# Causal mask of the attention scores moved from VectorE to an accumulating TensorE matmul, with all first-half probability evacuations given to VectorE

A Trainium2 kernel in raw Bass, reviewed for correctness before it was run.

## The reference

~~~python
import jax
import jax.numpy as jnp
from jax import lax
import numpy as np
D_MODEL = 1024
BATCH = 1
SEQ = 1024
DEPTH = 1
NORM_EPS = 1e-6
RWKV_HEAD = 64
RWKV_HEADS = 8
RWKV_DIM = RWKV_HEADS * RWKV_HEAD
DECAY_LORA = 64
ICLR_LORA = 64
GATE_LORA = 160
GN_EPS = 64e-5
MLA_HEADS = 8
Q_LORA = 256
KV_LORA = 128
NOPE_DIM = 64
ROPE_DIM = 32
V_DIM = 64
ROPE_THETA = 10000.0
Q_BLOCK = 128
D_FF = 4 * D_MODEL
RWKV_SIZES = (RWKV_DIM, RWKV_DIM, RWKV_DIM, DECAY_LORA, ICLR_LORA, GATE_LORA)
RWKV_COLS = 3 * RWKV_DIM + DECAY_LORA + ICLR_LORA + GATE_LORA
IN_SIZES = (RWKV_COLS, Q_LORA, KV_LORA, ROPE_DIM, D_MODEL, D_MODEL)
IN_COLS = RWKV_COLS + Q_LORA + KV_LORA + ROPE_DIM + 2 * D_MODEL
kernel_name = 'hybrid_rwkv7_mla_gated_block'
def _split(z, sizes):
    idx = []
    acc = 0
    for s in sizes[:-1]:
        acc += s
        idx.append(acc)
    return jnp.split(z, idx, axis=-1)
def rms_norm(x, g, eps=NORM_EPS):
    xf = x.astype(jnp.float32)
    y = xf * lax.rsqrt(jnp.mean(xf * xf, axis=-1, keepdims=True) + eps)
    return (y * g.astype(jnp.float32)).astype(x.dtype)
def token_shift(z, mu):
    prev = jnp.pad(z, ((0, 0), (1, 0), (0, 0)))[:, :-1]
    return z + (prev - z) * mu
def apply_rope(x, cos, sin):
    half = x.shape[-1] // 2
    x1, x2 = x[..., :half], x[..., half:]
    return jnp.concatenate([x1 * cos - x2 * sin, x2 * cos + x1 * sin], axis=-1)
def rwkv7_scan(r, decay, k, v, a, b):
    def step(state, inp):
        r_t, w_t, k_t, v_t, a_t, b_t = inp
        sa = jnp.einsum('bhvk,bhk->bhv', state, a_t)
        state = (state * w_t[:, :, None, :] + sa[..., None] * b_t[:, :, None, :]
                 + v_t[..., None] * k_t[:, :, None, :])
        y_t = jnp.einsum('bhvk,bhk->bhv', state, r_t)
        return state, y_t
    B, S, H, N = r.shape
    xs = tuple(jnp.moveaxis(t, 1, 0) for t in (r, decay, k, v, a, b))
    s0 = jnp.zeros((B, H, N, N), jnp.float32)
    _, ys = lax.scan(step, s0, xs)
    return jnp.moveaxis(ys, 0, 1)
def rwkv7_branch(zr, zk, zv, zw, za, zg, w0, w_up, a0, a_up, g_up, k_k, k_a, r_k,
                 ln_w, ln_b, w_o):
    f32 = jnp.float32
    B, S, _ = zr.shape
    heads = lambda t: t.reshape(B, S, RWKV_HEADS, RWKV_HEAD)
    w_pre = (w0 + jnp.tanh(zw) @ w_up).astype(f32)
    decay = jnp.exp(-jnp.exp(-jax.nn.softplus(-w_pre) - 0.5))
    a = jax.nn.sigmoid((a0 + za @ a_up).astype(f32))
    g = jax.nn.sigmoid(zg) @ g_up
    kk = heads((zk * k_k).astype(f32))
    kk = kk / jnp.maximum(jnp.linalg.norm(kk, axis=-1, keepdims=True), 1e-12)
    k = zk.astype(f32) * (1.0 + (a - 1.0) * k_a.astype(f32))
    r = heads(zr.astype(f32))
    k = heads(k)
    v = heads(zv.astype(f32))
    a = heads(a)
    y = rwkv7_scan(r, heads(decay), k, v, -kk, kk * a)
    mean = jnp.mean(y, axis=-1, keepdims=True)
    var = jnp.mean(jnp.square(y - mean), axis=-1, keepdims=True)
    y = (y - mean) * lax.rsqrt(var + GN_EPS)
    y = y.reshape(B, S, RWKV_DIM) * ln_w.astype(f32) + ln_b.astype(f32)
    bonus = jnp.sum(r * k * r_k.astype(f32), axis=-1, keepdims=True) * v
    y = (y + bonus.reshape(B, S, RWKV_DIM)) * g.astype(f32)
    return y.astype(zr.dtype) @ w_o
def mla_branch(c_q, c_kv, k_rope, cos, sin, q_norm, w_uq, kv_norm, w_ukv, w_o):
    B, S, _ = c_q.shape
    q = (rms_norm(c_q, q_norm) @ w_uq).reshape(B, S, MLA_HEADS, NOPE_DIM + ROPE_DIM)
    q_nope = q[..., :NOPE_DIM]
    q_rope = apply_rope(q[..., NOPE_DIM:], cos[:, :, None, :], sin[:, :, None, :])
    kv = (rms_norm(c_kv, kv_norm) @ w_ukv).reshape(B, S, MLA_HEADS, NOPE_DIM + V_DIM)
    k_nope = kv[..., :NOPE_DIM]
    v = kv[..., NOPE_DIM:]
    k_rope = apply_rope(k_rope, cos, sin)
    nb = S // Q_BLOCK
    qn_blocks = q_nope.reshape(B, nb, Q_BLOCK, MLA_HEADS, NOPE_DIM).transpose(1, 0, 3, 2, 4)
    qr_blocks = q_rope.reshape(B, nb, Q_BLOCK, MLA_HEADS, ROPE_DIM).transpose(1, 0, 3, 2, 4)
    kn = k_nope.transpose(0, 2, 1, 3)
    vh = v.transpose(0, 2, 1, 3)
    key_idx = jnp.arange(S)
    scale = (NOPE_DIM + ROPE_DIM) ** -0.5
    neg = jnp.finfo(jnp.float32).min
    def attend(args):
        qn_b, qr_b, blk = args
        s = (jnp.einsum('bhqd,bhkd->bhqk', qn_b, kn)
             + jnp.einsum('bhqr,bkr->bhqk', qr_b, k_rope))
        s = s.astype(jnp.float32) * scale
        q_idx = blk * Q_BLOCK + jnp.arange(Q_BLOCK)
        s = jnp.where(key_idx[None, :] <= q_idx[:, None], s, neg)
        p = jax.nn.softmax(s, axis=-1)
        return jnp.einsum('bhqk,bhkd->bhqd', p.astype(vh.dtype), vh)
    o = lax.map(attend, (qn_blocks, qr_blocks, jnp.arange(nb)))
    o = o.transpose(1, 0, 3, 2, 4).reshape(B, S, MLA_HEADS * V_DIM)
    return o @ w_o
def setup_inputs(seed: int = 0) -> dict:
    key = jax.random.key(seed)
    ks = jax.random.split(key, 32)
    f32 = jnp.float32
    L = DEPTH
    def nrm(k, shape, scale):
        return jax.random.normal(k, shape, f32) * scale
    def gain(k, shape):
        return 1.0 + 0.05 * jax.random.normal(k, shape, f32)
    return {
        'x': jax.random.normal(ks[0], (BATCH, SEQ, D_MODEL), f32),
        'positions': jnp.broadcast_to(jnp.arange(SEQ, dtype=jnp.int32)[None, :], (BATCH, SEQ)),
        'norm_mix': gain(ks[1], (L, D_MODEL)),
        'w_in': nrm(ks[2], (L, D_MODEL, IN_COLS), D_MODEL ** -0.5),
        'mu_shift': jax.random.uniform(ks[3], (L, RWKV_COLS), f32, 0.0, 1.0),
        'w0': jax.random.uniform(ks[4], (L, RWKV_DIM), f32, -6.0, 1.0),
        'w_up': nrm(ks[5], (L, DECAY_LORA, RWKV_DIM), 0.5 * DECAY_LORA ** -0.5),
        'a0': nrm(ks[6], (L, RWKV_DIM), 0.5),
        'a_up': nrm(ks[7], (L, ICLR_LORA, RWKV_DIM), 0.5 * ICLR_LORA ** -0.5),
        'g_up': nrm(ks[8], (L, GATE_LORA, RWKV_DIM), GATE_LORA ** -0.5),
        'k_k': 0.85 + 0.05 * jax.random.normal(ks[9], (L, RWKV_DIM), f32),
        'k_a': gain(ks[10], (L, RWKV_DIM)),
        'r_k': nrm(ks[11], (L, RWKV_HEADS, RWKV_HEAD), 0.1),
        'ln_w': gain(ks[12], (L, RWKV_DIM)),
        'ln_b': nrm(ks[13], (L, RWKV_DIM), 0.02),
        'w_o_rwkv': nrm(ks[14], (L, RWKV_DIM, D_MODEL), RWKV_DIM ** -0.5),
        'q_norm': gain(ks[15], (L, Q_LORA)),
        'w_uq': nrm(ks[16], (L, Q_LORA, MLA_HEADS * (NOPE_DIM + ROPE_DIM)), Q_LORA ** -0.5),
        'kv_norm': gain(ks[17], (L, KV_LORA)),
        'w_ukv': nrm(ks[18], (L, KV_LORA, MLA_HEADS * (NOPE_DIM + V_DIM)), KV_LORA ** -0.5),
        'w_o_mla': nrm(ks[19], (L, MLA_HEADS * V_DIM, D_MODEL), (MLA_HEADS * V_DIM) ** -0.5),
        'w_out': nrm(ks[20], (L, D_MODEL, D_MODEL), D_MODEL ** -0.5),
        'norm_ffn': gain(ks[21], (L, D_MODEL)),
        'w_ff_up': nrm(ks[22], (L, D_MODEL, D_FF), D_MODEL ** -0.5),
        'w_ff_down': nrm(ks[23], (L, D_FF, D_MODEL), D_FF ** -0.5),
        'norm_final': gain(ks[24], (D_MODEL,)),
    }
def reference(x, positions, norm_mix, w_in, mu_shift, w0, w_up, a0, a_up, g_up, k_k, k_a,
              r_k, ln_w, ln_b, w_o_rwkv, q_norm, w_uq, kv_norm, w_ukv, w_o_mla, w_out,
              norm_ffn, w_ff_up, w_ff_down, norm_final):
    half = ROPE_DIM // 2
    inv_freq = 1.0 / (ROPE_THETA ** (jnp.arange(half, dtype=jnp.float32) * (2.0 / ROPE_DIM)))
    ang = positions.astype(jnp.float32)[..., None] * inv_freq
    cos = jnp.cos(ang).astype(x.dtype)
    sin = jnp.sin(ang).astype(x.dtype)
    h = x
    for l in range(DEPTH):
        u = rms_norm(h, norm_mix[l])
        proj = u @ w_in[l]
        z_rwkv, c_q, c_kv, k_rope, gate_a, gate_b = _split(proj, IN_SIZES)
        z_rwkv = token_shift(z_rwkv, mu_shift[l])
        zr, zk, zv, zw, za, zg = _split(z_rwkv, RWKV_SIZES)
        y_a = rwkv7_branch(zr, zk, zv, zw, za, zg, w0[l], w_up[l], a0[l], a_up[l], g_up[l],
                           k_k[l], k_a[l], r_k[l], ln_w[l], ln_b[l], w_o_rwkv[l])
        y_b = mla_branch(c_q, c_kv, k_rope, cos, sin, q_norm[l], w_uq[l], kv_norm[l],
                         w_ukv[l], w_o_mla[l])
        merged = jax.nn.sigmoid(gate_a) * y_a + jax.nn.sigmoid(gate_b) * y_b
        h = h + merged @ w_out[l]
        f = rms_norm(h, norm_ffn[l]) @ w_ff_up[l]
        h = h + jnp.square(jax.nn.relu(f)) @ w_ff_down[l]
    return rms_norm(h, norm_final)
_drawn_inputs = setup_inputs
def setup_inputs(seed=0):
    import zlib
    import numpy as np
    out = dict(_drawn_inputs(seed))
    spreads = {}
    factors = {'w_up': 7.22,
     'k_k': 29.616,
     'k_a': 3.076,
     'ln_w': 17.054,
     'ln_b': 40.959,
     'q_norm': 8.0,
     'kv_norm': 8.0,
     'norm_ffn': 3.563,
     'r_k': 3.512}
    for name, (base, spread) in spreads.items():
        noise = np.random.default_rng([zlib.crc32(name.encode()), seed]).standard_normal(out[name].shape)
        drawn = base * np.exp(spread * noise) if base else spread * noise
        out[name] = jnp.asarray(drawn.astype(out[name].dtype))
    for name, factor in factors.items():
        out[name] = (out[name] * factor).astype(out[name].dtype)
    return out
~~~

## The kernel before

This version passed the check below.

Parts that the change does not touch are left out, as marked.

~~~python
import numpy as np
import concourse.bass as bass
from concourse import mybir
from contextlib import ExitStack
F32, F32R, I32 = mybir.dt.float32, mybir.dt.float32r, mybir.dt.int32
ALU = mybir.AluOpType
ACT = mybir.ActivationFunctionType
AXX = mybir.AxisListType.X
P = 128
T, D, FF = 1024, 1024, 4096
NT, KD, NF = T // P, D // P, FF // P
HALF = 512
NH = 8
RH = 64
RD = NH * RH
RC = RD // P
LORA_G = 160
RWKV_COLS = 3 * RD + 64 + 64 + LORA_G
NRC = -(-RWKV_COLS // P)
QL, KVL, ROPE, NOPE, VD = 256, 128, 32, 64, 64
CC = QL + KVL + ROPE
QH = NOPE + ROPE
GATE0 = RWKV_COLS + CC
CH = 64
NC = T // CH
BL = 32
NG = FF // (2 * P)
GC = 2 * D // P
G0 = NRC
DECAY = float(np.exp(-0.5))
NORM_EPS, GN_EPS = 1e-6, 64e-5
SM_SCALE = float(QH) ** -0.5
NEG = -3.0e38
KB = 256
VROWS = [("norm_mix", KD, P), ("norm_ffn", KD, P), ("mu", RWKV_COLS // P, P), ("mu_tail", 1, RWKV_COLS % P),
         ("w0", RC, P), ("a0", RC, P), ("k_k", RC, P), ("k_a", RC, P), ("r_k", RC, P),
         ("q_norm", QL // P, P), ("kv_norm", 1, P)]
VAT, _n = {}, 0
for _name, _rows, _w in VROWS:
    VAT[_name] = _n
    _n += _rows
NV = _n
WINDOWS = [("z", 12), ("z", 0), ("z", 4), ("z", 8), ("z", 13), ("z", 1), ("z", 5), ("z", 9), ("g", 2),
           ("z", 2), ("z", 6), ("z", 10), ("g", 3), ("z", 3), ("z", 7), ("z", 11), ("g", 4), ("g", 5),
           ("z", 14)] + [("g", q) for q in range(6, GC) if q != KD]
NW = len(WINDOWS)
INV_ROUNDS = (0, 9, 14, 18, 22, BL - 1)
INV_FIRST = 20
def r_window(c):
    return WINDOWS.index(("z", c))
def shifted(w):
    return sum(kind == "z" for kind, _ in WINDOWS[:w + 1])
def stored_gates(w):
    return sum(kind == "g" for kind, _ in WINDOWS[w % 2:w + 1:2])
TAIL = WINDOWS.index(("z", NRC - 1))
TW, TQ = RWKV_COLS % P, T // 4
TAIL_STORES = P // TW
C_FIRST = 3
def stored_late(w):
    return sum(2 * TAIL_STORES if m == NRC - 1 else 2 for kind, m in WINDOWS[:w] if kind == "z" and m > 3 * RC)
G_STORES = stored_late(NW)
TABLES = 4
OUTS = [o for g in range(2) for o in
        [(kind, g, j) for j in range(2) for kind in ("x", "rot")] + [(kind, g, j) for kind in ("q", "k") for j in range(NH // 2)]]
OUTS += [("v", i // 4, i) for i in range(NT)]
BANKS = 3 * (2, 6, 7, 4, 5, 3, 0, 1) + (2, 6, 7, 0, 4, 1, 5, 3)
def last_out(bank, n=len(OUTS)):
    return max(m for m in range(n) if BANKS[m] == bank)
def evacuated_act(n):
    return sum(kind in "qk" or kind == "v" and j % 2 == 0 for kind, _, j in OUTS[:n + 1])
def evacuated_dve(n):
    return TABLES + sum(kind != "v" or j % 2 == 1 for kind, _, j in OUTS[:n + 1])
FILL_UNITS = 16
INV_FREQ = (1.0 / (np.float32(10000.0) ** (np.arange(ROPE // 2, dtype=np.float32) * np.float32(2.0 / ROPE)))).astype(np.float32)
ROUND_MAGIC = 1.5 * 2.0 ** 23
TWO_PI = (6.28125, 0.0019350051879882812, 3.01991598e-07)
def halves(u):
    return 1 if u // NH < 4 else 2
groups = halves
def second_of(u):
    return max(0, u - 4 * NH)
def ex_of(u):
    return u + second_of(u)
pt_of = ex_of
def copied_act(n):
    return sum(NH <= u < 4 * NH and u % 2 == 1 for u in range(n))
class Chain:
    def __init__(self, sem):
        self.sem, self.base, self.n = sem, 0, 0
    def __call__(self, eng, ins):
        self.n += 1
        ins.then_inc(self.sem, 1)
        eng.wait_ge(self.sem, self.base + self.n)
    def enter(self, i, per):
        self.outer, self.per = self.base + self.n, per
        self.base, self.n = self.outer + i * per, 0
    def leave(self, trips):
        assert self.n == self.per, (self.n, self.per)
        self.base, self.n = self.outer + trips * self.per, 0
class Again:
    def __init__(self, sem, start):
        self.sem, self.start = sem, start
    def __call__(self, n):
        return self.sem, self.start + n
OPERANDS = ("A11", "A22", "A12", "S2", "S1", "S4", "S3")
# ... lines 106 to 111 left out
UP_ORDER = up_order()
UP_AT = {wp: n for n, wp in enumerate(UP_ORDER)}
def up_place(w, g):
    return {("A11", 1): "A22", ("A12", 1): "S3"}.get((w, g), w)
UP_FREE = []
# ... lines 117 to 123 left out
ADDED = {cg: n + 1 for n, cg in enumerate(add_order())}
DOWN = ((5, None, (1, 1), None, ((0, 0, -1), (0, 1, 1))),
# ... lines 126 to 131 left out
NS = NG // 2
ND = len(DOWN) * NS
def down_loads(s):
    return sum(1 + sum(at is not None for at in DOWN[t // NS][1:3]) for t in range(s % 2, s + 1, 2))
def down_sums(s):
    return sum(DOWN[t // NS][1] is not None for t in range(s + 1))
def down_splits(s):
    return sum(2 + (t >= 2 and (t - 2) // NS == len(DOWN) - 2) for t in range(s + 1))
def down_adds(q):
    return 4 * sum(len(DOWN[t][4]) for t in range(q + 1))
def program(nc, a, out):
    ctx = ExitStack()
    top = {}
    def place(at_kb, *tensors):
        with ExitStack() as here:
            if at_kb:
                here.enter_context(nc.sbuf_tensor(f"gap{len(top)}", [P, int(at_kb * KB)], F32))
            got = [here.enter_context(nc.sbuf_tensor(n, s, t)) for n, s, t in tensors]
        used = at_kb + sum(int(np.prod(s[1:])) for _, s, _ in tensors) / KB
        top[tensors[0][0]] = used
        assert used <= 207, (tensors[0][0], used)
        return got
    def sem(name):
        return ctx.enter_context(nc.semaphore(name))
    with ctx:
        (ident, vcol, vrow, bones, small, cneg, cmask, cosv, sinv, kr, rope_t,
         lam, sbon, psums, bsel) = place(
            0, ("ident", [P, P], F32), ("vcol", [P, 64], F32), ("vrow", [P, P], F32), ("bones", [P, P], F32),
            ("small", [P, 256], F32), ("cneg", [P, P], F32), ("cmask", [P, 2, 256], F32),
            ("cosv", [P, NT, 16], F32), ("sinv", [P, NT, 16], F32),
            ("kr", [P, NT, ROPE], F32), ("rope_t", [P, 4, NH, 16], F32),
            ("lam", [P, RC, NC], F32), ("sbon", [P, NT, RC, 2], F32), ("psums", [P, 2, NT * NH], F32),
            ("bsel", [P, 2 * BL], F32))
        rsum = kr[:].rearrange("p i r -> p (i r)")
        assert top["ident"] <= 11
        uT = place(11, ("uT_hi", [P, KD, T], F32R), ("uT_lo", [P, KD, T], F32R))
        xt, xjunk = place(75, ("xt", [P, NT, D], F32), ("xjunk", [P, D], F32))
        wc_raw, wc_hi, wc_lo, cnat = place(
            111, ("wc_raw", [P, KD, CC], F32), ("wc_hi", [P, KD, CC], F32R), ("wc_lo", [P, KD, CC], F32R),
            ("cnat", [P, NT, CC], F32))
        cT = place(163, ("cT_hi", [P, 3, T], F32R), ("cT_lo", [P, 3, T], F32R))
        uq_raw, ukv_raw = place(187, ("uq_raw", [P, 2, NH * QH], F32), ("ukv_raw", [P, NH * P], F32))
        invf, posr, posi, ang, ang_n = place(
            198, ("invf", [P, 16], F32), ("posr", [P, P], F32), ("posi", [P, P], I32),
# ... lines 176 to 184 left out
        cosT, sinT = place(197, ("cosT", [P, T], F32), ("sinT", [P, T], F32))
        qT, kT = place(99, ("qT", [P, NH, T], F32), ("kT", [P, NH, T], F32))
        vm, pexp = place(75, ("vm", [P, NT, NH * VD], F32), ("pexp", [P, 2, T], F32))
        pT, = place(163, ("pT", [P, 4, NT, P], F32))
        oT, = place(187, ("oT", [P, 4, T], F32))
        fw_raw, fw_hi = place(179, ("fw_raw", [P, KD, P], F32), ("fw_hi", [P, KD, P], F32R))
# ... lines 191 to 282 left out
        h_dram = nc.dram_tensor("h_spill", [NT, P, D], F32)
        f_dram = nc.dram_tensor("f_spill", [7, NG, P, HALF], F32)
        l_dram = nc.dram_tensor("l_spill", [RC, NT * 2, P, BL], F32)
        l21_dram = nc.dram_tensor("l21_spill", [RC, 2, BL, NT * 2 * BL], F32)
        x_dram = nc.dram_tensor("x_spill", [NT * NH, 2, 2, BL, BL], F32)
        z_dram = nc.dram_tensor("z_spill", [NT * NH, 2, BL, BL], F32)
        v_dram = nc.dram_tensor("v_spill", [RC, P, T], F32)
        g_dram = nc.dram_tensor("g_spill", [P, 2, T], F32)
        gt_dram = nc.dram_tensor("g_tail_spill", [2, TW, T], F32)
        r_dram = nc.dram_tensor("r_spill", [NT, NH, P], F32)
        o_dram = nc.dram_tensor("o_spill", [P, 4, T], F32)
        gate_dram = nc.dram_tensor("gate_spill", [2 * KD, P, T], F32)
        ps = [ctx.enter_context(nc.psum_tensor(f"bank{i}", [P, 512], F32)) for i in range(8)]
# ... lines 296 to 428 left out
        s_fr = sem("f_relu")
        s_fe = sem("f_squared")
        s_c1 = sem("first_product_copied")
        s_add = sem("f_blocks_added")
        s_xc = sem("f_sums")
        s_acc = sem("down_added")
        s_fin = sem("rows_finished")
        s_fir = sem("final_inverse_roots")
        s_out = sem("out_stored")
        s_pea = Again(s_posf, 1)
        s_hst = Again(s_spo, 16)
        s_bt, s_bn = Again(s_vt, 2), Again(s_vcol, 1)
        s_raw = Again(s_mx, 64)
        s_ts = Again(s_sc, 64)
        s_tp = Again(s_rsum, 2)
        s_ua = [Again(s_x[6 + b], 16) for b in range(2)]
        s_ub = [Again(s_w[b], 224) for b in range(2)]
        s_ws = Again(s_ex, 96)
        s_uph, s_upl = Again(s_uh, 3 + KD), Again(s_ul, 3 + KD)
        s_kept = {1: Again(s_gs[0], 112), 2: Again(s_gs[1], 96), 3: Again(s_spv, 64), 4: Again(s_spg, 16 * G_STORES), 5: Again(s_ls, 192),
                6: Again(s_xst, 32), 7: Again(s_zz, 128)}
        s_ld = [Again(s_x[b], 160) for b in range(2)]
        s_hx01 = (Again(s_or, 16), Again(s_ln, 32))
        s_ys = Again(s_pt, 96)
        s_dh, s_dl = Again(s_pe0, 64 - copied_act(64)), Again(s_pv, 32)
        s_dp = Again(s_qp, 32)
        s_hl = Again(s_v, 128)
        s_hT, s_hTh, s_hTl = Again(s_tr, 2 * KD), Again(s_hi, 2 * KD), Again(s_lo, 2 * KD)
        dch, ach, pch = Chain(sem("dve_chain")), Chain(sem("act_chain")), Chain(sem("pool_chain"))
        x_d = a["x"][0].rearrange("(i p) d -> i p d", p=P)
        win = a["w_in"][0].rearrange("(k p) n -> p k n", p=P)
        def of_half(x, g):
            return x.rearrange("p (w i) -> p w i", w=2)[:, :, 4 * g:4 * g + 4]
        def c_bank(g, c):
            return ((0, 1, 2), (3, 0, 1))[g][c]
        def uq_parts(dst, src):
            heads = src.rearrange("p (h q) -> p h q", q=QH)
            rope = dst[:, 0:2 * 2 * P].rearrange("p (g w h d) -> p g w h d", g=2, w=2, d=ROPE)
            by_group = heads.rearrange("p (g h) q -> p g h q", g=2)
            half = ROPE // 2
            return [(rope[:, :, 0], by_group[:, :, :, NOPE:QH]),
                    (rope[:, :, 1, :, 0:half], by_group[:, :, :, NOPE + half:QH]),
                    (rope[:, :, 1, :, half:ROPE], by_group[:, :, :, NOPE:NOPE + half]),
                    (dst[:, 2 * 2 * P:].rearrange("p (h c) -> p h c", c=NOPE), heads[:, :, 0:NOPE])]
# ... lines 473 to 482 left out
        with nc.Block() as block:
            @block.sync
            def _(sp):
# ... lines 486 to 530 left out
                sp.wait_ge(s_ct, TABLES + 8)
                sp.dma_start(kT[NOPE:QH, 1:NH, :], kT[NOPE:QH, 0:1, :].to_broadcast([ROPE, NH - 1, T])).then_inc(s_rd, 16)
                sp.wait_ge(s_eg, 16)
                for k in range(4):
# ... lines 535 to 544 left out
                sp.dma_start(fw_raw[:], win[:, :, GATE0 + KD * P:GATE0 + (KD + 1) * P]).then_inc(s_wc, 16)
                sp.wait_ge(s_pv, NT * NH // 2)
                load_w(0)
                load_w(1)
# ... lines 549 to 685 left out
                def load_step(s):
# ... lines 687 to 689 left out
                    if s >= 2:
                        sp.wait_ge(*s_dl(down_splits(s - 3) + 2))
                        if (s - 2) // NS == len(DOWN) - 2:
                            sp.wait_ge(*s_ys(down_sums(s - 2)))
# ... lines 694 to 699 left out
                    if src_a is not None:
                        if two_sums and s % NS >= 4:
                            sp.wait_ge(*s_dl(down_splits(s - 2)))
                        sp.dma_start(z_raw[s % 4][:] if two_sums else ya_raw[b],
                                     dn_d[:, src_a[0], g:g + 2, src_a[1] * HALF:(src_a[1] + 1) * HALF]).then_inc(s_ld[b].sem, 16)
# ... lines 705 to 752 left out
            @block.gpsimd
            def _(pool):
                pch(pool, nc.gpsimd.memset(small[:, 250:251], NORM_EPS))
                pch(pool, nc.gpsimd.memset(ident[:], 0.0))
                nc.gpsimd.affine_select(out=ident[:], in_=ident[:], compare_op=ALU.not_equal, fill=1.0, base=0,
                                        pattern=[[-1, P]], channel_multiplier=1).then_inc(s_const, 1)
                for j in range(ROPE // 2):
                    ins = nc.gpsimd.memset(invf[:, j:j + 1], float(INV_FREQ[j]))
                ins.then_inc(s_const, 1)
                pch(pool, nc.gpsimd.memset(cneg[:], 0.0))
                nc.gpsimd.affine_select(out=cneg[:], in_=cneg[:], compare_op=ALU.is_ge, fill=NEG, base=0,
                                        pattern=[[-1, P]], channel_multiplier=1).then_inc(s_cst2, 1)
                def rotate(x1, x2, o1, o2, cos, sin, t):
                    nc.gpsimd.tensor_tensor(t[0], x1, cos, ALU.mult)
                    nc.gpsimd.tensor_tensor(t[1], x2, sin, ALU.mult)
                    nc.gpsimd.tensor_tensor(t[2], x2, cos, ALU.mult)
                    pch(pool, nc.gpsimd.tensor_tensor(t[3], x1, sin, ALU.mult))
                    nc.gpsimd.tensor_tensor(o1, t[0], t[1], ALU.subtract)
                    return nc.gpsimd.tensor_tensor(o2, t[2], t[3], ALU.add)
                pool.wait_ge(s_sin, 4)
# ... lines 773 to 799 left out
                pool.wait_ge(s_bo, 6)
                pool.wait_ge(s_pv, NT * NH // 2)
                nc.gpsimd.memset(zbuf[:, :, 0:1], 0.0).then_inc(s_z0, 1)
                nc.gpsimd.memset(edec[:, :, 0:1], 1.0).then_inc(s_z0, 1)
# ... lines 804 to 856 left out
                def finish_y(i):
                    y = yc[:, i % 3, :]
                    pool.wait_ge(s_yn, i + 1)
                    pch(pool, nc.gpsimd.tensor_tensor(y, y, lnw[:], ALU.mult))
                    nc.gpsimd.tensor_tensor(y, y, bonus(i), ALU.add).then_inc(s_pn, 1)
                    pool.wait_ge(s_pn, i + 1)
# ... lines 863 to 873 left out
                    if i == NT - 1:
                        make_bonus(NT - 1)
                    if i + 1 < NT:
                        spread_state(2 * i + 2)
                for j in range(3):
                    sl = slice(j * P, (j + 1) * P)
                    pool.wait_ge(*s_ts(2 * j + 2))
                    nc.gpsimd.tensor_tensor(b11r[:, :, sl], t2r[:, :, sl], b11r[:, :, sl], ALU.subtract).then_inc(s_tp.sem, 1)
                    nc.gpsimd.tensor_tensor(b21r[:, :, sl], b21r[:, :, sl], t2r[:, :, sl], ALU.subtract).then_inc(s_tp.sem, 1)
            def copy_probs(act, u):
                n = u // NH + 1
                act.wait_ge(s_pt, pt_of(u) + 1)
                if u >= 4:
                    act.wait_ge(s_pv, u // 2 - 1)
                nc.scalar.activation(pT[:, u % 4, 0:n, :], ps[4][:, 0:n * P].rearrange("p (b q) -> p b q", q=P), ACT.Copy).then_inc(s_pea.sem, 1)
            def evac_second(act, u):
                i = u // NH
                act.wait_ge(s_pt, pt_of(u) + 2)
                if u >= 4:
                    act.wait_ge(s_pv, u // 2 - 1)
                nc.scalar.activation(pT[:, u % 4, 4:i + 1, :], ps[7][:, 0:(i - 3) * P].rearrange("p (b q) -> p b q", q=P),
                                     ACT.Copy).then_inc(s_pe1, 1)
            @block.scalar
            def _(act):
                act.wait_ge(s_const, 1)
                nc.scalar.activation(small[:, 252:253], ident[:, 0:1], ACT.Sqrt)
                def square_x(i):
                    act.wait_ge(s_x[i], 16)
# ... lines 902 to 992 left out
                for g in range(2):
                    act.wait_ge(s_ct, TABLES + 3 + g + 1)
                    nc.scalar.activation(kT[NOPE:QH, 0, g * HALF:(g + 1) * HALF], ps[4 + g][0:ROPE, :], ACT.Copy).then_inc(s_kr, 1)
                cT_high(1)
                act.wait_ge(s_eg, 16)
# ... lines 998 to 1014 left out
                act.wait_ge(s_qp, len(OUTS))
                round_fill(0)
                for u in range(NT * NH):
                    if u in (FILL_UNITS // 2 + 1, FILL_UNITS + 1):
                        evac_fill(0, u // FILL_UNITS, 1 + 2 * (u // FILL_UNITS), ACT.Copy)
                    if u == 3 * NH:
                        round_fill(1)
                    i, h = u // NH, u % NH
                    n = (i + 1) * P
                    if u >= 1 and copied_act(u) > copied_act(u - 1):
                        copy_probs(act, u - 1)
                    act.wait_ge(s_mx, u + 1)
                    if u >= 2:
                        act.wait_ge(s_pt, pt_of(u - 2) + groups(u - 2))
                    sc = small[:, 192 + u % 2:193 + u % 2]
                    b0 = 2 * (u % 2)
                    n0 = min(n, 512)
                    nc.scalar.activation(pexp[:, u % 2, 0:n0], ps[b0][:, 0:n0], ACT.Exp, bias=sc,
                                         accum_out=psums[:, 0, u:u + 1]).then_inc(s_ex, 1)
                    if n > 512:
                        nc.scalar.activation(pexp[:, u % 2, 512:n], ps[b0 + 1][:, 0:n - 512], ACT.Exp, bias=sc,
                                             accum_out=psums[:, 1, u:u + 1]).then_inc(s_ex, 1)
                    if u >= 1 and groups(u - 1) == 2:
# ... lines 1038 to 1235 left out
                def round_wo(b, loads, po):
# ... lines 1237 to 1239 left out
                    nc.scalar.activation(wo_hi[:, b], wo_raw[:, b], ACT.Copy).then_inc(s_uh, 1)
                def merged_hi(n, m0, halves=(0, 1)):
                    for g in halves:
                        act.wait_ge(s_mt, m0 + (g + 1))
# ... lines 1244 to 1389 left out
                def round_step(s):
# ... lines 1391 to 1399 left out
                    if q == len(DOWN) - 1:
                        nc.scalar.activation(x_hi[b][:, :, 0:3 * P], x_raw[b][:, :, 0:3 * P], ACT.Copy).then_inc(s_dh.sem, 1)
                        nc.scalar.activation(xlast[0][:, g // 4, (g % 4) * P:(g % 4 + 2) * P].rearrange("p (g t) -> p g t", t=P),
                                             x_raw[b][:, :, 3 * P:HALF], ACT.Copy).then_inc(s_dh.sem, 1)
                        return
                    nc.scalar.activation(x_hi[b], x_raw[b], ACT.Copy).then_inc(s_dh.sem, 1)
                    if DOWN[q][3] is not None:
                        act.wait_ge(*s_ys(down_sums(s)))
                    nc.scalar.activation(y_hi[b], yb_raw[b], ACT.Copy).then_inc(s_dh.sem, 1)
                def round_last(s):
                    g = 2 * (s % NS)
                    act.wait_ge(*s_ys(down_sums(s)))
                    nc.scalar.activation(ylast[0][:, g:g + 2, :], z_raw[s % 4][:], ACT.Copy).then_inc(s_dh.sem, 1)
                def final_square(n, i, adds, h0=0, h1=2):
                    act.wait_ge(s_acc, adds)
# ... lines 1415 to 1487 left out
            def _(dve):
                dve_ms = nc.vector.memset(vrow[:], 0.0)
                dve_ms.then_inc(s_vec, 1)
                dve.wait_ge(s_pos, 16)
                nc.vector.tensor_copy(posr[0:NT, :], posi[0:NT, :]).then_inc(s_posf, 1)
                dve.wait_ge(s_vt, 1)
                dve.wait_ge(s_const, 2)
# ... lines 1495 to 1607 left out
                for n, (kind, g, j) in enumerate(OUTS):
# ... lines 1609 to 1618 left out
                    elif kind == "v":
                        nc.vector.tensor_copy(vm[:, j, :], bank[:]).then_inc(s_qd, 1)
                    elif kind == "q":
                        nc.vector.tensor_scalar(qT[0:NOPE, 2 * j + 1, sl], bank[NOPE:P, :], SM_SCALE, None, ALU.mult).then_inc(s_qd, 1)
                    else:
                        nc.vector.tensor_copy(kT[0:NOPE, 2 * j + 1, sl], bank[NOPE:P, :]).then_inc(s_qd, 1)
                def row_max(u):
                    i = u // NH
                    dve.wait_ge(s_sc, u + 1)
                    if u == 0:
                        dve.wait_ge(s_cst2, 1)
                    if u >= 2:
                        dve.wait_ge(s_ex, ex_of(u - 2) + halves(u - 2))
                    b0, n = 2 * (u % 2), (i + 1) * P
                    db = ps[b0 + i // 4][:, (i % 4) * P:(i % 4 + 1) * P]
                    dch(dve, nc.vector.tensor_tensor(db, db, cneg[:], ALU.add))
                    m, sc = 160 + 4 * (u % 2), small[:, 192 + u % 2:193 + u % 2]
                    if n <= 512:
                        nc.vector.tensor_reduce(sc, ps[b0][:, 0:n], AXX, ALU.max, negate=True).then_inc(s_mx, 1)
                    else:
                        dch(dve, nc.vector.tensor_reduce(small[:, m + 1:m + 2], ps[b0][:], AXX, ALU.max, negate=True))
                        dch(dve, nc.vector.tensor_reduce(small[:, m + 2:m + 3], ps[b0 + 1][:, 0:n - 512], AXX, ALU.max, negate=True))
                        nc.vector.tensor_tensor(sc, small[:, m + 1:m + 2], small[:, m + 2:m + 3], ALU.min).then_inc(s_mx, 1)
                def pt_first(u):
                    i = u // NH
                    n = min(i + 1, 4)
                    dve.wait_ge(s_pt, pt_of(u) + 1)
                    if u >= 4:
                        dve.wait_ge(s_pv, u // 2 - 1)
                    nc.vector.tensor_copy(pT[:, u % 4, 0:n, :], ps[4][:, 0:n * P].rearrange("p (b q) -> p b q", q=P)).then_inc(s_pe0, 1)
                def o_evac(i):
                    dve.wait_ge(s_pv, NH // 2 * (i + 1))
                    nc.vector.tensor_copy(oT[:, :, i * P:(i + 1) * P], ps[5 + i % 2][:].rearrange("p (c t) -> p c t", t=P)).then_inc(s_ote, 1)
                def inverse_sums():
# ... lines 1653 to 1660 left out
                    ins.then_inc(s_on, 1)
                def rest_fill(n):
                    dve.wait_ge(s_wch, KD + 2 + n)
                    nc.vector.tensor_tensor(fw_lo[:], fw_raw[:], fw_hi[:].bitcast(F32), ALU.subtract).then_inc(s_wcl, 1)
                rest_fill(0)
                for u in range(NT * NH):
                    if u == 3 * NH + 2:
                        rest_fill(1)
                    row_max(u)
                    if u >= 1 and copied_act(u) == copied_act(u - 1):
                        pt_first(u - 1)
                    if u % NH == 3 and u > NH:
                        o_evac(u // NH - 1)
                pt_first(NT * NH - 1)
                inverse_sums()
                o_evac(NT - 1)
                dve.wait_ge(s_rtr, 1)
                nc.vector.tensor_copy(rT[0:NT * NH, :], ps[4][0:NT * NH, 0:P]).then_inc(s_rsum, 1)
                def rest_w(w):
# ... lines 1680 to 1683 left out
                def shift(w):
                    n, slot = WINDOWS[w][1], w % 2
                    to = (ar[:, n, 1, :] if n < RC else zk[:, n - RC, :] if n < 2 * RC else zw[:] if n == 3 * RC else zdif[:])
                    before = [m for kind, m in WINDOWS[:w] if kind == "z"]
                    v_stored = sum(2 * RC <= m < 3 * RC for m in before)
                    g_stored = stored_late(w)
                    dve.wait_ge(s_ze, 2 * w + 2)
# ... lines 1691 to 1956 left out
                def rest_out(k):
                    dve.wait_ge(s_wh, NW + k + 1)
                    nc.vector.tensor_tensor(wout_lo[k], wout_raw[k], wout_hi[k].bitcast(F32), ALU.subtract).then_inc(s_wl, 1)
                def merge(n, b, loads, m0, between=None, halves=(0, 1)):
                    for g in halves:
                        sl = slice(g * HALF, (g + 1) * HALF)
# ... lines 1963 to 2125 left out
                def rest_step(s):
# ... lines 2127 to 2132 left out
                    n = down_splits(s - 1)
                    dve.wait_ge(*s_dh(n + 1))
                    if q == len(DOWN) - 1:
                        g = 2 * (s % NS)
                        nc.vector.tensor_tensor(x_lo[b][:, :, 0:3 * P], x_raw[b][:, :, 0:3 * P], x_hi[b][:, :, 0:3 * P].bitcast(F32),
                                                ALU.subtract).then_inc(s_dl.sem, 1)
                        dve.wait_ge(*s_dh(n + 2))
                        hi, lo = [x[:, g // 4, (g % 4) * P:(g % 4 + 2) * P].rearrange("p (g t) -> p g t", t=P) for x in xlast]
                        nc.vector.tensor_tensor(lo, x_raw[b][:, :, 3 * P:HALF], hi.bitcast(F32), ALU.subtract).then_inc(s_dl.sem, 1)
                    else:
                        nc.vector.tensor_tensor(x_lo[b], x_raw[b], x_hi[b].bitcast(F32), ALU.subtract).then_inc(s_dl.sem, 1)
                        dve.wait_ge(*s_dh(n + 2))
                        nc.vector.tensor_tensor(y_lo[b], yb_raw[b], y_hi[b].bitcast(F32), ALU.subtract).then_inc(s_dl.sem, 1)
                def sum_last(s):
                    b = s % 2
                    dve.wait_ge(*s_dl(down_splits(s - 1) + 2))
                    dve.wait_ge(*s_ld[b](16 * down_loads(s)))
                    nc.vector.tensor_tensor(z_raw[s % 4][:], yb_raw[b], z_raw[s % 4][:], ALU.add).then_inc(s_ys.sem, 1)
                def rest_last(s):
                    g = 2 * (s % NS)
                    dve.wait_ge(*s_dh(down_splits(s + 2)))
                    nc.vector.tensor_tensor(ylast[1][:, g:g + 2, :], z_raw[s % 4][:], ylast[0][:, g:g + 2, :].bitcast(F32),
                                            ALU.subtract).then_inc(s_dl.sem, 1)
                def down_add(q, t):
                    n = down_adds(q - 1) + t * len(DOWN[q][4])
# ... lines 2158 to 2275 left out
            def _(pe):
                pe.wait_ge(s_const, 1)
                pe.wait_ge(s_posf, 1)
                nc.tensor.transpose(ps[6][:, 0:NT], posr[0:NT, :], ident[0:NT, 0:NT]).then_inc(s_vt, 1)
                pe.wait_ge(s_vec, 1 + 16 * (len(VROWS) - 1 + TAIL_STORES))
                nc.tensor.transpose(ps[7][:, 0:NV], vrow[0:NV, :], ident[0:NV, 0:NV]).then_inc(s_vt, 1)
                def transpose_x(n):
                    g, k = n // KD, n % KD
# ... lines 2284 to 2390 left out
                for n in range(len(OUTS)):
                    project(n)
                def scores(u):
                    i, h = u // NH, u % NH
                    n, b0 = (i + 1) * P, 2 * (u % 2)
                    if u >= 2:
                        pe.wait_ge(s_ex, ex_of(u - 2) + halves(u - 2))
                    for g in range(halves(u)):
                        w = min(n - 512 * g, 512)
                        ins = nc.tensor.matmul(ps[b0 + g][:, 0:w], qT[0:QH, h, i * P:(i + 1) * P],
                                               kT[0:QH, h, 512 * g:512 * g + w], start=True, stop=True)
                    ins.then_inc(s_sc, 1)
                def transpose_probs(u):
                    i = u // NH
                    for g in range(groups(u)):
                        pe.wait_ge(s_ex, ex_of(u) + g + 1)
                        if g == 0 and u >= 1:
                            pe.wait_ge(s_pe0, u - copied_act(u))
                            if copied_act(u):
                                pe.wait_ge(*s_pea(copied_act(u)))
                        if g == 1 and second_of(u):
                            pe.wait_ge(s_pe1, second_of(u))
                        for b in range(4 * g, min(i + 1, 4 * g + 4)):
                            ins = nc.tensor.transpose(ps[4 if g == 0 else 7][:, (b % 4) * P:(b % 4 + 1) * P],
                                                      pexp[:, u % 2, b * P:(b + 1) * P], ident[:])
                        ins.then_inc(s_pt, 1)
                def values(n):
                    u = 2 * n
                    i, c = n // (NH // 2), n % (NH // 2)
                    pe.wait_ge(s_pe0, u + 2 - copied_act(u + 2))
                    if copied_act(u + 2):
                        pe.wait_ge(*s_pea(copied_act(u + 2)))
                    if c == 0 and i >= 2:
                        pe.wait_ge(s_ote, i - 1)
                    for b in range(i + 1):
                        if b == 4:
                            pe.wait_ge(s_pe1, second_of(u + 1) + 1)
                        for h in range(2):
                            ins = nc.tensor.matmul(ps[5 + i % 2][64 * h:64 * h + 64, c * P:(c + 1) * P],
                                                   vm[:, b, (2 * c + h) * VD:(2 * c + h + 1) * VD], pT[:, (u + h) % 4, b, :],
                                                   start=(b == 0), stop=(b == i))
                    ins.then_inc(s_pv, 1)
                def fill(bank, g, j0, j1):
                    for j in range(j0, j1):
                        k = j // 3
                        st, mv = ((fw_hi, uT[0]), (fw_lo, uT[0]), (fw_hi, uT[1]))[j % 3]
                        ins = nc.tensor.matmul(ps[bank][:], st[:, k, :], mv[:, k, g * HALF:(g + 1) * HALF],
                                               start=(j == 0), stop=(j == 3 * KD - 1))
                    if j1 == 3 * KD:
                        ins.then_inc(s_cp, 1)
                pe.wait_ge(s_qa, evacuated_act(last_out(0)))
                pe.wait_ge(s_qd, evacuated_dve(last_out(0)))
                pe.wait_ge(s_rd, 16 * (1 + 16))
                scores(0)
                for u in range(NT * NH):
                    if u + 1 < NT * NH:
                        scores(u + 1)
                    if u < 2:
                        n = last_out((1, 3)[u])
                        pe.wait_ge(s_qa, evacuated_act(n))
                        pe.wait_ge(s_qd, evacuated_dve(n))
                    if u >= 3 and u % 2 == 1:
                        values((u - 3) // 2)
                    if u < FILL_UNITS:
                        if u == 0:
                            pe.wait_ge(s_wcl, KD + 2)
                        g, j = 2 * u // FILL_UNITS, 6 * KD // FILL_UNITS * (u % (FILL_UNITS // 2))
                        fill(1 + 2 * g, g, j, j + 6 * KD // FILL_UNITS)
                    transpose_probs(u)
                    if u == 4 * NH - 2:
                        pe.wait_ge(s_ce, NT + 4)
                n = NT * NH // 2 - 1
                pe.wait_ge(s_wcl, KD + 3)
                fill(2, 0, 0, 6)
                values(n)
                pe.wait_ge(s_pe0, NT * NH - copied_act(NT * NH))
                pe.wait_ge(s_rsum, 1)
                nc.tensor.transpose(ps[4][0:NT * NH, 0:P], psums[:, 0, :], ident[:]).then_inc(s_rtr, 1)
                fill(2, 0, 6, 3 * KD)
                fill(3, 1, 0, 3 * KD)
                def tail_chunk(w):
                    slot = w % 2
                    pe.wait_ge(s_wl, w + 1)
                    pe.wait_ge(s_ze, 2 * (w - 2) + 2)
                    for k in range(KD):
# ... lines 2476 to 2499 left out
                def pre(c):
# ... lines 2501 to 2507 left out
                    for r, b0 in ((0, 4), (64, 6)):
                        for g in range(2):
                            nc.tensor.matmul(ps[b0 + g][:], wau[r:r + 64, c * P:(c + 1) * P], zw[r:r + 64, g * HALF:(g + 1) * HALF],
                                             start=True, stop=True).then_inc(s_pre, 1)
                def k_squares(c):
                    pe.wait_ge(s_sq, c + 1)
                    for g in range(2):
                        nc.tensor.matmul(ps[4 + g][:], bones[:], rn[:, g * HALF:(g + 1) * HALF],
                                         start=True, stop=True).then_inc(s_sq2, 1)
                def bonus_sums(c):
                    pe.wait_ge(s_rk, c + 1)
# ... lines 2519 to 2760 left out
                for n in range(2 * RC):
# ... lines 2762 to 2771 left out
                    nc.tensor.matmul(ps[g_bank(n)][:], gupt[0:NS3, c * P:(c + 1) * P], sgt_r[0:NS3, sl],
                                     start=False, stop=True).then_inc(s_gm, 1)
                def branch(b, g, w, first=None):
                    src, sl = (yin, oin)[w], slice(g * HALF, (g + 1) * HALF)
# ... lines 2776 to 2909 left out
                def step(q, b, splits, done, start, stop, tiles):
                    pe.wait_ge(*s_dl(splits))
                    for t in tiles:
                        for w in range(2):
# ... lines 2914 to 2936 left out
                for g in range(NS):
                    step(q, g % 2, down_splits(NS * q + g - 1) + 2, 2 * g, g == 0, g == NS - 1, range(3))
                pe.wait_ge(*s_dl(down_splits(ND - 1)))
                for g in range(NG):
                    x = [p[:, g // 4, (g % 4) * P:(g % 4 + 1) * P] for p in xlast]
# ... lines 2942 to 2945 left out
_INS = ['x', 'positions', 'norm_mix', 'w_in', 'mu_shift', 'w0', 'w_up', 'a0', 'a_up', 'g_up', 'k_k', 'k_a', 'r_k', 'ln_w',
        'ln_b', 'w_o_rwkv', 'q_norm', 'w_uq', 'kv_norm', 'w_ukv', 'w_o_mla', 'w_out', 'norm_ffn', 'w_ff_up', 'w_ff_down',
        'norm_final']
def kernel(**inputs):
# ... lines 2950 to 2953 left out
    for name in _INS:
        v = np.ascontiguousarray(inputs[name])
        arrays[f"in_{name}"] = v
        aps[name] = nc.dram_tensor(f"in_{name}", v.shape, mybir.dt.from_np(v.dtype), kind="ExternalInput").ap()
    out = nc.dram_tensor("out_0", (1, T, D), F32, kind="ExternalOutput").ap()
# ... lines 2959 to 2962 left out
~~~

## The change

The causal mask no longer costs a VectorE read-modify-write of PSUM for each unit. GpSimd prepares float32r copies of the identity (`identr`) and of the triangular mask (`cneg`), and TensorE adds the mask to the diagonal block as a last accumulating matmul of each score group. `NEG` becomes a power of two, so that float32r holds it exactly. VectorE time freed in `row_max` pays for the twelve probability copies that ScalarE used to make, so `copied_act`, `copy_probs` and `s_pea` go away and `s_pe0` counts every unit.

~~~diff
--- before.py
+++ after.py
@@ -29,9 +29,9 @@
 G0 = NRC
 DECAY = float(np.exp(-0.5))
 NORM_EPS, GN_EPS = 1e-6, 64e-5
 SM_SCALE = float(QH) ** -0.5
-NEG = -3.0e38
+NEG = -2.0 ** 127
 KB = 256
 VROWS = [("norm_mix", KD, P), ("norm_ffn", KD, P), ("mu", RWKV_COLS // P, P), ("mu_tail", 1, RWKV_COLS % P),
          ("w0", RC, P), ("a0", RC, P), ("k_k", RC, P), ("k_a", RC, P), ("r_k", RC, P),
          ("q_norm", QL // P, P), ("kv_norm", 1, P)]
@@ -81,10 +81,8 @@
     return max(0, u - 4 * NH)
 def ex_of(u):
     return u + second_of(u)
 pt_of = ex_of
-def copied_act(n):
-    return sum(NH <= u < 4 * NH and u % 2 == 1 for u in range(n))
 class Chain:
     def __init__(self, sem):
         self.sem, self.base, self.n = sem, 0, 0
     def __call__(self, eng, ins):
@@ -156,15 +154,16 @@
     with ctx:
         (ident, vcol, vrow, bones, small, cneg, cmask, cosv, sinv, kr, rope_t,
          lam, sbon, psums, bsel) = place(
             0, ("ident", [P, P], F32), ("vcol", [P, 64], F32), ("vrow", [P, P], F32), ("bones", [P, P], F32),
-            ("small", [P, 256], F32), ("cneg", [P, P], F32), ("cmask", [P, 2, 256], F32),
+            ("small", [P, 256], F32), ("cneg", [P, P], F32R), ("cmask", [P, 2, 256], F32),
             ("cosv", [P, NT, 16], F32), ("sinv", [P, NT, 16], F32),
             ("kr", [P, NT, ROPE], F32), ("rope_t", [P, 4, NH, 16], F32),
             ("lam", [P, RC, NC], F32), ("sbon", [P, NT, RC, 2], F32), ("psums", [P, 2, NT * NH], F32),
             ("bsel", [P, 2 * BL], F32))
         rsum = kr[:].rearrange("p i r -> p (i r)")
-        assert top["ident"] <= 11
+        identr, = place(10.5, ("identr", [P, P], F32R))
+        assert top["ident"] <= 10.5
         uT = place(11, ("uT_hi", [P, KD, T], F32R), ("uT_lo", [P, KD, T], F32R))
         xt, xjunk = place(75, ("xt", [P, NT, D], F32), ("xjunk", [P, D], F32))
         wc_raw, wc_hi, wc_lo, cnat = place(
             111, ("wc_raw", [P, KD, CC], F32), ("wc_hi", [P, KD, CC], F32R), ("wc_lo", [P, KD, CC], F32R),
@@ -434,9 +433,8 @@
         s_acc = sem("down_added")
         s_fin = sem("rows_finished")
         s_fir = sem("final_inverse_roots")
         s_out = sem("out_stored")
-        s_pea = Again(s_posf, 1)
         s_hst = Again(s_spo, 16)
         s_bt, s_bn = Again(s_vt, 2), Again(s_vcol, 1)
         s_raw = Again(s_mx, 64)
         s_ts = Again(s_sc, 64)
@@ -449,9 +447,9 @@
                 6: Again(s_xst, 32), 7: Again(s_zz, 128)}
         s_ld = [Again(s_x[b], 160) for b in range(2)]
         s_hx01 = (Again(s_or, 16), Again(s_ln, 32))
         s_ys = Again(s_pt, 96)
-        s_dh, s_dl = Again(s_pe0, 64 - copied_act(64)), Again(s_pv, 32)
+        s_dh, s_dl = Again(s_pe0, 64), Again(s_pv, 32)
         s_dp = Again(s_qp, 32)
         s_hl = Again(s_v, 128)
         s_hT, s_hTh, s_hTl = Again(s_tr, 2 * KD), Again(s_hi, 2 * KD), Again(s_lo, 2 * KD)
         dch, ach, pch = Chain(sem("dve_chain")), Chain(sem("act_chain")), Chain(sem("pool_chain"))
@@ -758,10 +756,11 @@
                                         pattern=[[-1, P]], channel_multiplier=1).then_inc(s_const, 1)
                 for j in range(ROPE // 2):
                     ins = nc.gpsimd.memset(invf[:, j:j + 1], float(INV_FREQ[j]))
                 ins.then_inc(s_const, 1)
-                pch(pool, nc.gpsimd.memset(cneg[:], 0.0))
-                nc.gpsimd.affine_select(out=cneg[:], in_=cneg[:], compare_op=ALU.is_ge, fill=NEG, base=0,
+                pch(pool, nc.gpsimd.tensor_scalar(identr[:], ident[:], 1.0, 0.0, ALU.mult, ALU.add))
+                pch(pool, nc.gpsimd.tensor_scalar(cneg[:], ident[:], 0.0, 0.0, ALU.mult, ALU.add))
+                nc.gpsimd.affine_select(out=cneg[:], in_=cneg[:].bitcast(F32), compare_op=ALU.is_ge, fill=NEG, base=0,
                                         pattern=[[-1, P]], channel_multiplier=1).then_inc(s_cst2, 1)
                 def rotate(x1, x2, o1, o2, cos, sin, t):
                     nc.gpsimd.tensor_tensor(t[0], x1, cos, ALU.mult)
                     nc.gpsimd.tensor_tensor(t[1], x2, sin, ALU.mult)
@@ -879,14 +878,8 @@
                     sl = slice(j * P, (j + 1) * P)
                     pool.wait_ge(*s_ts(2 * j + 2))
                     nc.gpsimd.tensor_tensor(b11r[:, :, sl], t2r[:, :, sl], b11r[:, :, sl], ALU.subtract).then_inc(s_tp.sem, 1)
                     nc.gpsimd.tensor_tensor(b21r[:, :, sl], b21r[:, :, sl], t2r[:, :, sl], ALU.subtract).then_inc(s_tp.sem, 1)
-            def copy_probs(act, u):
-                n = u // NH + 1
-                act.wait_ge(s_pt, pt_of(u) + 1)
-                if u >= 4:
-                    act.wait_ge(s_pv, u // 2 - 1)
-                nc.scalar.activation(pT[:, u % 4, 0:n, :], ps[4][:, 0:n * P].rearrange("p (b q) -> p b q", q=P), ACT.Copy).then_inc(s_pea.sem, 1)
             def evac_second(act, u):
                 i = u // NH
                 act.wait_ge(s_pt, pt_of(u) + 2)
                 if u >= 4:
@@ -1020,10 +1013,8 @@
                     if u == 3 * NH:
                         round_fill(1)
                     i, h = u // NH, u % NH
                     n = (i + 1) * P
-                    if u >= 1 and copied_act(u) > copied_act(u - 1):
-                        copy_probs(act, u - 1)
                     act.wait_ge(s_mx, u + 1)
                     if u >= 2:
                         act.wait_ge(s_pt, pt_of(u - 2) + groups(u - 2))
                     sc = small[:, 192 + u % 2:193 + u % 2]
@@ -1624,15 +1615,11 @@
                         nc.vector.tensor_copy(kT[0:NOPE, 2 * j + 1, sl], bank[NOPE:P, :]).then_inc(s_qd, 1)
                 def row_max(u):
                     i = u // NH
                     dve.wait_ge(s_sc, u + 1)
-                    if u == 0:
-                        dve.wait_ge(s_cst2, 1)
                     if u >= 2:
                         dve.wait_ge(s_ex, ex_of(u - 2) + halves(u - 2))
                     b0, n = 2 * (u % 2), (i + 1) * P
-                    db = ps[b0 + i // 4][:, (i % 4) * P:(i % 4 + 1) * P]
-                    dch(dve, nc.vector.tensor_tensor(db, db, cneg[:], ALU.add))
                     m, sc = 160 + 4 * (u % 2), small[:, 192 + u % 2:193 + u % 2]
                     if n <= 512:
                         nc.vector.tensor_reduce(sc, ps[b0][:, 0:n], AXX, ALU.max, negate=True).then_inc(s_mx, 1)
                     else:
@@ -1666,9 +1653,9 @@
                 for u in range(NT * NH):
                     if u == 3 * NH + 2:
                         rest_fill(1)
                     row_max(u)
-                    if u >= 1 and copied_act(u) == copied_act(u - 1):
+                    if u >= 1:
                         pt_first(u - 1)
                     if u % NH == 3 and u > NH:
                         o_evac(u // NH - 1)
                 pt_first(NT * NH - 1)
@@ -2396,19 +2383,18 @@
                     if u >= 2:
                         pe.wait_ge(s_ex, ex_of(u - 2) + halves(u - 2))
                     for g in range(halves(u)):
                         w = min(n - 512 * g, 512)
-                        ins = nc.tensor.matmul(ps[b0 + g][:, 0:w], qT[0:QH, h, i * P:(i + 1) * P],
-                                               kT[0:QH, h, 512 * g:512 * g + w], start=True, stop=True)
-                    ins.then_inc(s_sc, 1)
+                        nc.tensor.matmul(ps[b0 + g][:, 0:w], qT[0:QH, h, i * P:(i + 1) * P],
+                                         kT[0:QH, h, 512 * g:512 * g + w], start=True, stop=(g + 1 < halves(u)))
+                    nc.tensor.matmul(ps[b0 + i // 4][:, (i % 4) * P:(i % 4 + 1) * P], identr[:], cneg[:],
+                                     start=False, stop=True, skip_group_check=True).then_inc(s_sc, 1)
                 def transpose_probs(u):
                     i = u // NH
                     for g in range(groups(u)):
                         pe.wait_ge(s_ex, ex_of(u) + g + 1)
                         if g == 0 and u >= 1:
-                            pe.wait_ge(s_pe0, u - copied_act(u))
-                            if copied_act(u):
-                                pe.wait_ge(*s_pea(copied_act(u)))
+                            pe.wait_ge(s_pe0, u)
                         if g == 1 and second_of(u):
                             pe.wait_ge(s_pe1, second_of(u))
                         for b in range(4 * g, min(i + 1, 4 * g + 4)):
                             ins = nc.tensor.transpose(ps[4 if g == 0 else 7][:, (b % 4) * P:(b % 4 + 1) * P],
@@ -2416,11 +2402,9 @@
                         ins.then_inc(s_pt, 1)
                 def values(n):
                     u = 2 * n
                     i, c = n // (NH // 2), n % (NH // 2)
-                    pe.wait_ge(s_pe0, u + 2 - copied_act(u + 2))
-                    if copied_act(u + 2):
-                        pe.wait_ge(*s_pea(copied_act(u + 2)))
+                    pe.wait_ge(s_pe0, u + 2)
                     if c == 0 and i >= 2:
                         pe.wait_ge(s_ote, i - 1)
                     for b in range(i + 1):
                         if b == 4:
@@ -2440,8 +2424,9 @@
                         ins.then_inc(s_cp, 1)
                 pe.wait_ge(s_qa, evacuated_act(last_out(0)))
                 pe.wait_ge(s_qd, evacuated_dve(last_out(0)))
                 pe.wait_ge(s_rd, 16 * (1 + 16))
+                pe.wait_ge(s_cst2, 1)
                 scores(0)
                 for u in range(NT * NH):
                     if u + 1 < NT * NH:
                         scores(u + 1)
@@ -2462,9 +2447,9 @@
                 n = NT * NH // 2 - 1
                 pe.wait_ge(s_wcl, KD + 3)
                 fill(2, 0, 0, 6)
                 values(n)
-                pe.wait_ge(s_pe0, NT * NH - copied_act(NT * NH))
+                pe.wait_ge(s_pe0, NT * NH)
                 pe.wait_ge(s_rsum, 1)
                 nc.tensor.transpose(ps[4][0:NT * NH, 0:P], psums[:, 0, :], ident[:]).then_inc(s_rtr, 1)
                 fill(2, 0, 6, 3 * KD)
                 fill(3, 1, 0, 3 * KD)
~~~

## The check

The check is the build for the chip, then a run in the instruction-level simulator with its race detector on. The run must end, and the outputs must be finite and agree with the reference within bounds. The ways it can end:

A. it passes
B. a data race: two accesses to the same memory (SBUF, PSUM or DRAM) that nothing orders, a PSUM bank conflict among them
C. a semaphore race: a wait that different increments can meet, or an increment or clear that is not ordered with a wait and can change what the wait sees
D. deadlock or hang: instructions wait on each other for ever, whether the build finds the cycle, the simulator stops, or the run times out
E. NaN or inf turns up in an output or on the way
F. wrong values: finite, but they differ from the reference by more than the check allows
G. a read of memory that was never written or still holds another tile's data, or an access out of bounds
H. the build refuses the kernel: no space, an operand or instruction that the hardware rules do not allow, or a check of the builder such as low-precision accumulation
I. the chip stops the program with an error

## The review, before the run

**Space.** The first `place` sums to 2688 words per partition, which is exactly 10.5 KB, so `assert top["ident"] <= 10.5` holds. `identr` takes 512 bytes and ends at 11, where `uT` starts. Gap names stay unique because `top` grows with each call. Only an omitted `place` over 10.5–11 could collide, which is unlikely.

**Score accumulation.** The diagonal block lies in bank `b0 + i // 4`. That is the only bank for u < 32 and the second bank from u = 32. `stop=(g + 1 < halves(u))` leaves exactly that bank open. The fp32 matmul with `start=True` sets the written bits on columns 0:w, so the `start=False` matmul adds. This fits the Trainium skill's "PSUM — Partial Sum Buffer". `.then_inc(s_sc, 1)` sits on the last matmul, still one per unit, so `Again(s_sc, 64)` stands. The group's last matmul covers only a sub-range, under `skip_group_check=True`, which leaves a small builder risk.

**Numerics.** Each masked output gets one product 1 · (−2^127) and otherwise zeros. Everything is finite and exact in float32r. `Exp` of the masked entries is 0, as before.

**Counts.** `pt_first` runs for u−1 = 0..62 and once for 63, so `s_pe0` reaches 64. That matches `Again(s_pe0, 64)` and `pe.wait_ge(s_pe0, NT * NH)`. The transposes of u wait for `s_pe0 >= u`, so bank 4 has been read by then. `values(n)` waits for `u + 2`, which covers both of its `pT` slots.

**Deadlock.** At odd trip u, PE's `values((u-3)//2)` needs `pt_first(u-2)`. That needs the transposes of trip u−2 and older `values`, and follows `row_max(u-1)` on VectorE, whose `scores(u-1)` was issued in trip u−2. `transpose_probs(u)` needs `pt_first(u-1)`, which follows `row_max(u)`, and `scores(u)` was issued one trip earlier. No cycle appears.

**VectorE chain.** One `dch` per unit is gone. `sc` is still guarded by the `s_ex` wait. The partial maxima in `small` are still separated by the two remaining chained reductions. Safe.

**Mask to PE.** `pe.wait_ge(s_cst2, 1)` precedes `scores(0)`. `identr` is chained before the `affine_select` that increments `s_cst2`, so both operands are ordered for PE.

**GpSimd preamble: the least trusted place.** The order on that queue is now:
- `pch(pool, nc.gpsimd.memset(ident[:], 0.0))`
- `affine_select(out=ident[:], ...)`, which increments `s_const`
- sixteen memsets of `invf`, the last incrementing `s_const`
- `pch(pool, nc.gpsimd.tensor_scalar(identr[:], ident[:], 1.0, 0.0, ...))`

The last instruction reads the `ident` that `affine_select` wrote. GpSimd does not wait between the two: `s_const` is incremented but this queue never waits on it, and the last `pch` wait covered the memset only. Before the change nothing on GpSimd read `ident` at this point, so no wait was needed.

Elsewhere the kernel orders same-engine read-after-write by a completion wait. The `ident` memset is chained before its in-place `affine_select`. `rotate` chains `t[3]` before `t[0]`..`t[3]` are read. `finish_y` chains the product before its in-place add. The skill's "VectorE: DVE Perf Modes" reports stale same-engine reads without a semaphore, and "GPSIMD Engine Reference" says consecutive Pool instructions are no barrier between cores. Here each core reads its own partitions and memsets lie between, so silicon would probably give the right bytes. A detector that asks for an ordering edge finds none.

The second read of `ident`, for `cneg`, is covered by the wait that follows `identr`. The in-place `affine_select` on `cneg` is chained too.

**Build rules.** Both float32r operands are written by instructions with float32r output. `affine_select` with an F32 input and an F32R output is the unproven form.

A 0.25, B 0.60, C 0.01, D 0.02, E 0.01, F 0.02, G 0.01, H 0.07, I 0.01

Forecast: B

## The result

The version failed with a data race.

~~~text
RaceCondition: Single-core race (core 0)
READ(ident) without proper synchronization with prior op WRITE(ident) which is Pool instruction #8, but this READ is only synchronized with Pool instructions through #6.
Prior Instruction I-1022 :  PL TensorScalarAffineSelect out=[dt.float32@ident_set:[[128, 128], [1, 128]]] in=[R[Pool_val_1065353216_1023], dt.float32@ident_set:[[128, 128], [1, 128]]] base=0 pattern=[[-1, 128]] channel_multiplier=1 compare_op=AluOpType.not_equal fill_value=nan  update:S[constants_made]++1
Current Instruction I-1041 :  PL TensorScalarPtr out=[dt.float32r@identr_set:[[128, 128], [1, 128]]] in=[dt.float32@ident_set:[[128, 128], [1, 128]], 1, 0] op0=AluOpType.mult reverse0=False op1=AluOpType.add reverse1=False apply_transpose=False is_tensor_scalar_addr=False is_scalar_tensor_tensor=False is_tensor_tensor_scan=False negate_second_output=False  update:S[pool_chain]++1
~~~

## The repair

A later version passed the same check. Against the failing version:

~~~diff
--- before.py
+++ after.py
@@ -751,18 +751,19 @@
             @block.gpsimd
             def _(pool):
                 pch(pool, nc.gpsimd.memset(small[:, 250:251], NORM_EPS))
                 pch(pool, nc.gpsimd.memset(ident[:], 0.0))
                 nc.gpsimd.affine_select(out=ident[:], in_=ident[:], compare_op=ALU.not_equal, fill=1.0, base=0,
                                         pattern=[[-1, P]], channel_multiplier=1).then_inc(s_const, 1)
                 for j in range(ROPE // 2):
                     ins = nc.gpsimd.memset(invf[:, j:j + 1], float(INV_FREQ[j]))
                 ins.then_inc(s_const, 1)
+                pool.wait_ge(s_const, 2)
                 pch(pool, nc.gpsimd.tensor_scalar(identr[:], ident[:], 1.0, 0.0, ALU.mult, ALU.add))
                 pch(pool, nc.gpsimd.tensor_scalar(cneg[:], ident[:], 0.0, 0.0, ALU.mult, ALU.add))
                 nc.gpsimd.affine_select(out=cneg[:], in_=cneg[:].bitcast(F32), compare_op=ALU.is_ge, fill=NEG, base=0,
                                         pattern=[[-1, P]], channel_multiplier=1).then_inc(s_cst2, 1)
                 def rotate(x1, x2, o1, o2, cos, sin, t):
                     nc.gpsimd.tensor_tensor(t[0], x1, cos, ALU.mult)
                     nc.gpsimd.tensor_tensor(t[1], x2, sin, ALU.mult)
                     nc.gpsimd.tensor_tensor(t[2], x2, cos, ALU.mult)
                     pch(pool, nc.gpsimd.tensor_tensor(t[3], x1, sin, ALU.mult))
@@ -2379,19 +2380,19 @@
                     project(n)
                 def scores(u):
                     i, h = u // NH, u % NH
                     n, b0 = (i + 1) * P, 2 * (u % 2)
                     if u >= 2:
                         pe.wait_ge(s_ex, ex_of(u - 2) + halves(u - 2))
                     for g in range(halves(u)):
                         w = min(n - 512 * g, 512)
                         nc.tensor.matmul(ps[b0 + g][:, 0:w], qT[0:QH, h, i * P:(i + 1) * P],
-                                         kT[0:QH, h, 512 * g:512 * g + w], start=True, stop=(g + 1 < halves(u)))
+                                         kT[0:QH, h, 512 * g:512 * g + w], start=True, stop=True)
                     nc.tensor.matmul(ps[b0 + i // 4][:, (i % 4) * P:(i % 4 + 1) * P], identr[:], cneg[:],
                                      start=False, stop=True, skip_group_check=True).then_inc(s_sc, 1)
                 def transpose_probs(u):
                     i = u // NH
                     for g in range(groups(u)):
                         pe.wait_ge(s_ex, ex_of(u) + g + 1)
                         if g == 0 and u >= 1:
                             pe.wait_ge(s_pe0, u)
                         if g == 1 and second_of(u):
~~~

## Which parts matter

Each of these was run through the same check:

- only the part of the repair at lines 2388 to 2388 (from `kT[0:QH, h, 512 * g:512 * g + w], start=True, stop=(g + 1 < halves(u))`) of the failing version: failed with a data race, as before

## Why

**The fault.** On the GpSimd queue, `ident` is built in two steps. First comes `pch(pool, nc.gpsimd.memset(ident[:], 0.0))`, then `nc.gpsimd.affine_select(out=ident[:], in_=ident[:], ...)`, which ends in `.then_inc(s_const, 1)`. Sixteen memsets of `invf` follow, and the last one also increments `s_const`. The change then adds this line:

`pch(pool, nc.gpsimd.tensor_scalar(identr[:], ident[:], 1.0, 0.0, ALU.mult, ALU.add))`

It reads `ident`, and nothing makes GpSimd wait for the `affine_select` before it.

**Why the existing waits do not help.** `Chain.__call__` takes an instruction already issued, attaches an increment of the chain semaphore to it and then makes the engine wait for that count. A `pch` therefore waits for its own instruction and for nothing issued later. The last `pch` before the new line covers the memset of `ident`. The `affine_select` increments `s_const`, not the pool chain, and GpSimd does not wait on `s_const` there. The `pch` around the new line waits only after the read has been issued.

**How the message comes about.** The prior instruction is the `TensorScalarAffineSelect` writing `ident`, with `update:S[constants_made]++1`. The current one is the `TensorScalarPtr` from `ident` to `identr`, with `update:S[pool_chain]++1`. The write is Pool instruction #8, and the read is ordered only through #6. The detector does not take program order between two compute instructions on GpSimd as completion. In the version before, `cneg` began with its own memset, so nothing at this point read `ident` on GpSimd and no wait was missing.

**The repair.** The line that removes the race is `pool.wait_ge(s_const, 2)`, placed before the `tensor_scalar`. In the lines shown, `s_const` gets one increment from the `affine_select` and one from the last `invf` memset. A value of 2 needs both, so the write of `ident` has completed when the read is issued. This is a real completion wait on the producer, so it cures the missing order and does not merely silence the check. It cannot block, since both increments belong to earlier instructions of the same queue that wait on nothing after them. The next line, which reads `ident` for `cneg`, is covered too.

**The other edit.** The repair also changes `stop=(g + 1 < halves(u))` to `stop=True` on the score matmul. Run alone, that part failed with a data race, as before. It has nothing to do with this fault.

**What is not settled.** The wait without the `stop` edit was not run. The failing run stopped at the race in the preamble, so it does not show whether the old `stop` value would have been refused or misread later in the kernel. It is also not shown which instructions the numbers #6 and #8 count besides the visible ones.

## On a chip

Probably little harm on the chip, though no run shows it: the Trainium skill page "GPSIMD Engine Reference" documents stale reads for partitions that a different core wrote in the preceding Pool instruction, whereas here input and output cover the same partitions and sixteen memsets lie between. The page also says that consecutive Pool instructions are no barrier and that completion gates only what waits on the semaphore, so the kernel has no wait that guarantees the order; a stale read would put a wrong identity into `identr` and so a wrong mask into the scores.

## The review in hindsight

The review was right in both letter and place. The deciding step was to list the GpSimd preamble in queue order and ask, for the new read of `ident`, which wait covers its last writer: "`s_const` is incremented but this queue never waits on it, and the last `pch` wait covered the memset only." It supported this with the kernel's own habit of chaining same-engine reads after writes, as in `rotate` and `finish_y`. It also argued that the read for `cneg` was covered by the wait after `identr`, which the failing run did not reach.

Its caution about the accumulation group ("a small builder risk") concerns the score matmul that the repair also edited. The partial run shows that this edit does not touch the race, and nothing shown says whether the old `stop` value would have failed by itself. Giving that place a low chance and the preamble the highest matches the evidence.

## What to carry to other kernels

When a change adds a read of a constant on the same engine that built it, find the last instruction that writes the constant and the wait or explicit drain that covers it. A semaphore raised for other engines does not order its own queue until that queue waits on it, or on a later increment of an engine that waited on it, and a chain helper's wait does not cover an instruction issued after the one it was given. Where two increments go to one semaphore, a wait for the count that needs both covers both, as `pool.wait_ge(s_const, 2)` does.
